# A change to a kernel

A Trainium2 kernel in Tile. Each change is traced through the code before it is run; then its result is given, and at the end why.

## The inputs

From the reference program:

~~~python
D_MODEL = 1024
BATCH = 1
SEQ = 256
DEPTH = 2
N_MIXERS = 2
N_RWKV_LAYERS = (DEPTH + 1) // 2
N_DSA_LAYERS = DEPTH // 2
N_META = 16
D_FF = 2816
NORM_EPS = 1e-6
HEAD_DIM = 64
ROPE_DIM = HEAD_DIM // 4
ROPE_THETA = 500000.0
RWKV_HEADS = D_MODEL // HEAD_DIM
D_DECAY_LORA = 64
D_AAA_LORA = 64
D_GATE_LORA = 160
RWKV_LN_EPS = 64e-5
ATT_HEADS = D_MODEL // HEAD_DIM
ATT_KV_HEADS = 4
ATT_GROUP = ATT_HEADS // ATT_KV_HEADS
IDX_HEADS = 8
IDX_DIM = 64
TOPK_MAX = 256
Q_BLOCK = 128
ATT_Q_W = ATT_HEADS * HEAD_DIM
ATT_KV_W = ATT_KV_HEADS * HEAD_DIM
IDX_Q_W = IDX_HEADS * IDX_DIM
ATT_SPLITS = (ATT_Q_W, ATT_Q_W + ATT_KV_W, ATT_Q_W + 2 * ATT_KV_W,
              ATT_Q_W + 2 * ATT_KV_W + IDX_Q_W, ATT_Q_W + 2 * ATT_KV_W + IDX_Q_W + IDX_DIM)
ATT_IN_W = ATT_Q_W + 2 * ATT_KV_W + IDX_Q_W + IDX_DIM + IDX_HEADS
DEPTH_2 = 1
RET_HEADS = 4
RET_DV = D_MODEL // RET_HEADS
RET_DK = RET_DV // 2
RET_CHUNK = 128
SC_WIDTH = D_MODEL
CONV_WIDTH = 3
NSA_DH = 64
WINDOW = 512
def setup_inputs(seed=0):
    out = dict(first_inputs(seed))
    for name, value in second_inputs(seed + 1).items():
        if name != "x":
            out[name + "_2"] = value
    return out
def setup_inputs(seed=0):
    import zlib
    import numpy as np
    out = dict(_drawn_inputs(seed))
    spreads = {}
    factors = {'rk_w1': 2.879,
     'rk_w2': 3.019,
     'rk_k_k': 2.696,
     'at_q_g': 8.0,
     'at_k_g': 8.0,
     'attn_norm_w_2': 3.171,
     'ret_norm_w_2': 39.097,
     'nsa_cmp_pos_2': 200.0,
     'ffn_norm_w_2': 15.925,
     'final_norm_w_2': 20.354,
     'nsa_cmp_w1_2': 3.472,
     'nsa_cmp_w2_2': 3.124}
    for name, (base, spread) in spreads.items():
        noise = np.random.default_rng([zlib.crc32(name.encode()), seed]).standard_normal(out[name].shape)
        drawn = base * np.exp(spread * noise) if base else spread * noise
        out[name] = __import__('jax').numpy.asarray(drawn.astype(out[name].dtype))
    for name, factor in factors.items():
        out[name] = (out[name] * factor).astype(out[name].dtype)
    return out
~~~

## The kernel

This version passes the check below. Parts that the changes do not touch are left out, as marked.

~~~python
import math
from contextlib import ExitStack
import numpy as np
import concourse.bass as bass
import concourse.bacc as bacc
import concourse.tile as tile
from concourse import mybir
F32 = mybir.dt.float32
F32R = mybir.dt.float32r
I32 = mybir.dt.int32
AF = mybir.ActivationFunctionType
OP = mybir.AluOpType
AX = mybir.AxisListType
PSUM = bass.MemoryType.PSUM
D = 1024
T = 272
S = 256
M0 = 16
FF = 2816
KC = 8
NEG = -1e30
CDEC = math.exp(-0.5)
def constants():
# ... lines 24 to 28 left out
    hsel = np.zeros((128, 4, 32), f)
    back = np.zeros((128, 4, 128), f)
# ... lines 31 to 60 left out
    ed = np.concatenate([np.tile(np.eye(64), (1, 2)), np.zeros((64, 128))], 0)
    out["c_dsa"] = np.concatenate([np.tile(c64, (2, 1)), np.tile(s64, (2, 1)), r128, dup, ca, cb, ed], 1).astype(f)
    theta = 10000.0 ** (-np.linspace(0.0, 1.0, 64))
    ang = np.arange(S)[:, None] * theta[None, :]
    cr = np.tile(np.cos(ang).T, (2, 1)); sr = np.tile(np.sin(ang).T, (2, 1))
# ... lines 66 to 84 left out
class Program:
    BT = 16
    HT = 8
    def __init__(self, nc, n_blocks, debug=()):
# ... lines 89 to 93 left out
        dt = lambda n, s, kind="ExternalInput": nc.dram_tensor(n, s, F32, kind=kind).ap()
# ... lines 95 to 104 left out
        scratch = lambda n, s: nc.dram_tensor(n, s, F32, kind="Internal").ap()
        self.d_blk, self.d_blk4 = scratch("blk", (128, 1024)), scratch("blk4", (16, 256))
        self.d_inv, self.d_inv4 = scratch("inv", (2, 128, 1024)), scratch("inv4", (16, 256))
    VECS = (
# ... lines 109 to 113 left out
    def n_vecs(self):
        n = 0
        for name, c in self.VECS:
            self.vec_names[name] = n
            n += c
        return n
    def v(self, name, c=0, rows=slice(0, 128)):
        i = self.vec_names[name] + c
        return self.vecs[rows, i:i + 1]
    def open_stream(self):
        self.cur = None
        self.pos = self.rot = self.fetched = 0
        self.blocks = {}
        self.q = self.nc.sync
        self.turn = self.on_pool = 0
    def load(self, n=1):
        for _ in range(n):
            b = self.fetched
            if b >= self.d_w.shape[0]:
                return
            self.fetched += 1
            raw = self.p_raw.tile([128, self.BT * 128], F32, name="raw", tag="raw", bufs=self.RAW)
            w = self.HT * 128 if b == 0 else self.BT * 128
            for o in range(0, self.BT * 128, w):
                self.q.dma_start(out=raw[:, o:o + w], in_=self.d_w[b, :, o:o + w])
            self.blocks[b] = raw
    def half(self, specs):
# ... lines 141 to 152 left out
        hi = self.p_spl.tile([128, self.HT, 128], F32R, name="whi", tag="whi", bufs=self.SPL)
        lo = self.p_spl.tile([128, self.HT, 128], F32R, name="wlo", tag="wlo", bufs=self.SPL)
# ... lines 155 to 163 left out
    def mm3(self, p, w, i, x, first, last):
        hi, lo = w
        nc = self.nc
        nc.tensor.matmul(p, hi[:, i], x[0], start=first, stop=False)
        nc.tensor.matmul(p, hi[:, i], x[1], start=False, stop=False)
        nc.tensor.matmul(p, lo[:, i], x[0], start=False, stop=last)
    def ps(self, name="mm"):
        return self.p_ps.tile([128, 512], F32, name="ps_" + name, tag=name, bufs={"mm": 4, "ax": 3, "po": 1}[name])
    def gemm(self, specs, X, N):
        p = self.ps()
        w = self.half(specs)
        for k in range(len(specs)):
            self.mm3(p[:, :N], w, k, X[k], k == 0, k == len(specs) - 1)
        return p[:, :N]
    def col(self, name, lead, m, n=KC, k0=0, cols=None, rows=None):
        cols = cols if cols is not None else (m * 128, 128)
        if rows is not None:
            return [(name, lead, rows[k], cols) for k in range(n)]
        return [(name, lead, ((k0 + k) * 128, 128), cols) for k in range(n)]
    def t(self, shape=None, dt=F32, bufs=None, name="t"):
        shape = shape or [128, T]
        return self.p_tmp.tile(shape, dt, name=name, tag="t", bufs=bufs or self.TMP)
    def lab(self, n):
        pass
    def dump(self, name, ap):
        if name in self.debug:
            shape = tuple(ap.shape)
            d = self.nc.dram_tensor("dbg_" + name, shape, F32, kind="ExternalOutput").ap()
            self.nc.sync.dma_start(out=d, in_=ap)
            self.dumps.append("dbg_" + name)
    def rsqrt(self, ms, y, t):
        v = self.nc.vector
        v.tensor_scalar(t.bitcast(I32), ms.bitcast(I32), 1, None, op0=OP.arith_shift_right)
        v.tensor_scalar(y.bitcast(I32), t.bitcast(I32), -1, 0x5F3759DF, op0=OP.mult, op1=OP.add)
        for _ in range(3):
            v.tensor_mul(t, y, y)
            v.scalar_tensor_tensor(t, t, -0.5, ms, op0=OP.mult, op1=OP.mult)
            v.scalar_tensor_tensor(y, t, 1.5, y, op0=OP.add, op1=OP.mult)
    def split_x(self, hi, lo, src, scale=1.0):
        nc = self.nc
        nc.scalar.activation(hi, src, AF.Copy, scale=scale)
        if isinstance(scale, float) and scale == 1.0:
            nc.vector.tensor_sub(lo, src, hi.bitcast(F32))
        else:
            nc.vector.scalar_tensor_tensor(lo, src, scale, hi.bitcast(F32), op0=OP.mult, op1=OP.subtract)
    def x_tiles(self):
        X = []
        self.xt = []
        for i in range(2):
            hi = self.p_x.tile([128, 4, T], F32R, name=f"xh{i}", tag=f"xh{i}")
            lo = self.p_x.tile([128, 4, T], F32R, name=f"xl{i}", tag=f"xl{i}")
            self.xt += [hi, lo]
            for c in range(4):
                X.append((hi[:, c], lo[:, c]))
        return X
    def rsqrt_pool(self, ms, y, t):
        g = self.nc.gpsimd
        g.tensor_scalar(y.bitcast(I32), ms.bitcast(I32), -0.5, 1597463007.0, op0=OP.mult, op1=OP.add)
        for _ in range(3):
            g.tensor_mul(t, y, y)
            g.tensor_mul(t, t, ms)
            g.tensor_scalar(t, t, -0.5, 1.5, op0=OP.mult, op1=OP.add)
            g.tensor_mul(y, y, t)
    def sumsq(self, t0, copy=True, act=False):
        nc = self.nc
        A, G, PE = nc.scalar, nc.gpsimd, nc.tensor
# ... lines 230 to 244 left out
        p = self.ps("ax")
# ... lines 246 to 248 left out
        r = [self.p_x.tile([128, 4], F32, name=x, tag=x, bufs=2)[:, :nb] for x in ("rms", "rt", "rtm")]
# ... lines 250 to 252 left out
        p = self.ps("ax")
# ... lines 254 to 264 left out
        y = self.p_x.tile([128, T], F32, name="rstd", tag="rstd", bufs=1)[:, :n]
        A.activation(y, p[:, :n], AF.Copy)
        return y
    def norm_x(self, g, t0, act=False):
        n = T - t0
        X = [(a[:, :n], b[:, :n]) for a, b in self.x_tiles()]
        for c in range(KC):
            self.split_x(X[c][0], X[c][1], self.h[c][:, t0:], self.v(g, c))
        return X, self.sumsq(t0, act=act)
    def ffn(self, layer, idx, g, t0=0):
        nc = self.nc
        n = T - t0
        with ExitStack() as es:
            P = es.enter_context(self.tc.tile_pool(name="ffn", bufs=1))
            X, rstd = self.norm_x(g, t0, (layer, idx) == (0, 0))
            H = []
            for j in range(22):
# ... lines 282 to 288 left out
                hh = P.tile([128, n], F32R, name=f"hh{j}")
                hl = P.tile([128, n], F32R, name=f"hl{j}")
# ... lines 291 to 304 left out
    def rwkv(self):
        nc, tc = self.nc, self.tc
        V, A, G, PE = nc.vector, nc.scalar, nc.gpsimd, nc.tensor
        es = ExitStack()
        P0 = es.enter_context(tc.tile_pool(name="rk0", bufs=1))
        half = lambda name: [P0.tile([128, 4, T], F32, name=f"{name}{i}", tag=f"{name}{i}") for i in range(2)]
        sig, aa, kk, kr = (half(x) for x in ("sig", "aa", "kk", "kr"))
        sg, sgb = P0.tile([128, T], F32, name="sg"), P0.tile([128, T], F32, name="sgb")
        cw = P0.tile([128, 528], F32, name="c_wkv")
# ... lines 314 to 316 left out
        omx = P0.tile([128, 48], F32, name="omx")
# ... lines 318 to 320 left out
        hb = P0.tile([128, 32], F32, name="hb")
# ... lines 322 to 324 left out
        hn = [P0.tile([128, 320], F32, name=f"hn{c}", tag=f"hv{c}") for c in range(KC)]
        rstd = self.sumsq(0, False, True)
# ... lines 327 to 329 left out
        def mixed(i, c):
            x = self.t(name="xm")
            V.scalar_tensor_tensor(x, dh[c], self.v(f"mix{i}", c), hn[c][:, 1:T + 1], op0=OP.mult, op1=OP.add)
            return x
        def head_rsqrt(squares, op, a, b):
            blk = [(o, min(o, T - 128)) for o in range(0, T, 128)]
            ps = self.ps("ax")
# ... lines 337 to 344 left out
            ps = self.ps("ax")
# ... lines 346 to 351 left out
        def mixed_x(i, tag):
            X = self.x_tiles()
            tmp = [P0.tile([128, 4, T], F32, name="xm", tag=f"{tag}{hf}") for hf in range(2)]
# ... lines 355 to 367 left out
        with ExitStack() as e1:
            P1 = e1.enter_context(tc.tile_pool(name="rk1", bufs=1))
            sm = P1.tile([128, 4096], F32, name="sm")
# ... lines 371 to 375 left out
            for c in range(KC):
                d = P1.tile([128, T], F32, name=f"dh{c}")
                (G if c % 2 else V).tensor_sub(d, hn[c][:, :T], hn[c][:, 1:T + 1])
                dh.append(d)
            pl = self.ps("ax")
# ... lines 381 to 387 left out
            X = mixed_x(2, "rr")
            for m in range(8):
                for o, arr in ((0, sig), (64, aa)):
                    p = self.ps("ax")
# ... lines 392 to 394 left out
            p1, p2 = self.ps("po"), self.ps("mm")
# ... lines 396 to 403 left out
            for hf in range(2):
                cs = P0.tile([128, 4, T], F32, name="cs", tag=f"gg{hf}")
# ... lines 406 to 412 left out
        P2 = es.enter_context(tc.tile_pool(name="rk2", bufs=1))
        CH = [(c * 64, 64) for c in range(4)] + [(256, 16)]
        own = lambda par: slice(64 * par, 64 * par + 64)
        W, LK, PC, N, N4, AR = [], [], [], [], [], []
        lk4 = self.p_x.tile([128, 2, 4, 2, 16], F32, name="lk4", tag="rstd")
        LK4 = [lk4[:, hf] for hf in range(2)]
        gmb = gmask.rearrange("p (a s) -> p a s", a=2)
        for hf in range(2):
            self.lab(f"k{hf}")
            w = P2.tile([128, 4, 2, 2, T], F32, name=f"W{hf}", tag=f"W{hf}")
            lk = P2.tile([128, 4, 4, 2, 64], F32, name=f"LK{hf}")
            pc = P2.tile([128, 4, 4], F32, name=f"PC{hf}")
# ... lines 425 to 427 left out
            pi = P0.tile([128, 4, T], F32, name="pi", tag=f"rr{hf}")
# ... lines 429 to 433 left out
            SQ = []
            for q in range(4):
# ... lines 436 to 438 left out
                A.activation(pp(kk, m), p, AF.Copy, scale=self.v("k_k", m))
                sq = self.t(name="kk2")
                A.activation(sq, pp(kk, m), AF.Square)
                SQ.append(sq)
                f = self.t(name="kf")
                A.activation(f, pp(aa, m), AF.Identity, scale=hb[:, 16 + m:17 + m], bias=hb[:, 24 + m:25 + m])
# ... lines 445 to 452 left out
            for q in range(4):
                p = self.ps("ax")
                PE.matmul(p[:, :T], self.back[0:8, q], inv, start=True, stop=True)
                for par in range(2):
                    r = own(par)
# ... lines 458 to 462 left out
            n = P0.tile([128, 4, 256], F32, name=f"N{hf}", tag=f"kk{hf}")
            n4 = P2.tile([128, 4, 16], F32, name="Ne", tag=f"Ne{hf}")
# ... lines 465 to 467 left out
                p = self.ps("ax")
# ... lines 469 to 473 left out
            p = self.ps("ax")
# ... lines 475 to 478 left out
            for par in range(2):
                r = slice(64 * par, 64 * par + 16)
                V.tensor_mul(n4[r], p[r, 0:64].rearrange("p (q s) -> p q s", q=4), gmb[r, None, 0, 0:16].to_broadcast([16, 4, 16]))
            self.lab("dma")
# ... lines 483 to 496 left out
        nbt = self.p_raw.tile([128, 2, 32, 32], F32, name="nb", tag="raw", bufs=self.RAW)
# ... lines 498 to 516 left out
        X = mixed_x(0, "rr")
# ... lines 518 to 521 left out
        for hf in range(2):
            w, lk, lk4 = W[hf], LK[hf], LK4[hf]
            ar = P0.tile([128, 4, T], F32, name=f"AR{hf}", tag=f"sig{hf}")
# ... lines 525 to 532 left out
            for q in range(4):
                for par in range(2):
                    r, ro = own(par), own(1 - par)
                    p = self.ps("mm").rearrange("p (c a s) -> p c a s", c=4, a=2)
                    for c in range(4):
                        PE.matmul(p[:, c], lk[r, q, c].rearrange("p o s -> p (o s)"), w[r, q, par, :, c * 64:c * 64 + 64], start=True, stop=True)
                    V.tensor_mul(ar[r, q, 0:256].rearrange("p (c s) -> p c s", c=4), p[r, :, 1], gmb[r, None, 1].to_broadcast([64, 4, 64]))
                    o = w[ro, q, par, :, 0:256].rearrange("p a (c s) -> p c a s", c=4)
                    if par:
                        V.tensor_mul(o, p[ro], gmb[ro, None].to_broadcast([64, 4, 2, 64]))
                    else:
                        A.activation(o, p[ro], AF.Copy)
                        G.tensor_mul(o, o, gmb[ro, None].to_broadcast([64, 4, 2, 64]))
            p4 = [self.ps("mm")[:, 0:128].rearrange("p (q a s) -> p q a s", q=4, a=2) for _ in range(2)]
            for par in range(2):
                for q in range(4):
                    for o in range(2):
                        PE.matmul(p4[par][64 * o:64 * o + 16, q], lk4[own(par), q, o], w[own(par), q, par, :, 256:], start=True, stop=True)
                r, ro = (slice(64 * o, 64 * o + 16) for o in (par, 1 - par))
                V.tensor_mul(ar[r, :, 256:], p4[par][r, :, 1], gmb[r, None, 1, 0:16].to_broadcast([16, 4, 16]))
                V.tensor_mul(w[ro, :, par, :, 256:], p4[par][ro], gmb[ro, None, :, 0:16].to_broadcast([16, 4, 2, 16]))
        self.lab("invback")
        XI, TI = [], []
        for hf in range(2):
            xi = P0.tile([128, 4, 256], F32, name=f"X{hf}", tag=f"aa{hf}")
            xe = P2.tile([128, 4, 16], F32, name="Xe", tag=f"Ne{hf}")
            ti = P0.tile([128, 4, 4, 2, 32], F32, name=f"T{hf}", tag=f"kr{hf}")
# ... lines 560 to 573 left out
        X = mixed_x(3, "gg")
        self.lab("v")
        vv = [P0.tile([128, 320], F32, name=f"vv{m}", tag=f"hv{m}") for m in range(8)]
# ... lines 577 to 582 left out
        gw = self.p_raw.tile([128, 1280], F32, name="gw", tag="raw", bufs=self.RAW)
        nc.sync.dma_start(out=gw, in_=self.d_small[:, 4096:5376])
        gg = half("gg")
        def bonus(hf):
            self.lab("bonus")
            for m in range(4 * hf, 4 * hf + 4):
                p = self.ps("po")
                PE.matmul(p[:, :T], self.bones, pp(rr, m), start=True, stop=True)
                V.tensor_mul(pp(rr, m), vv[m][:, :T], p[:, :T])
        def gate(hf):
            self.lab("g2")
            for m in range(4 * hf, 4 * hf + 4):
                p = self.ps("po")
                r = slice(32 * (m % 4), 32 * (m % 4) + 32)
                PE.matmul(p[:, :T], gw[:, m * 128:(m + 1) * 128], sg, start=True, stop=False)
                PE.matmul(p[:, :T], gw[r, 1024 + m // 4 * 128:1024 + m // 4 * 128 + 128], sgb[r], start=False, stop=True)
                V.scalar_tensor_tensor(pp(rr, m), pp(rr, m), self.v("lnx_b", m), p[:, :T], op0=OP.add, op1=OP.mult)
                A.activation(pp(gg, m), p[:, :T], AF.Copy, scale=self.v("lnx_g", m))
        self.lab("bkt")
        for hf in range(2):
            for q in range(4):
                l4 = LK[hf][:, q].rearrange("p c o s -> p c (o s)")
                p = self.ps("ax")
# ... lines 606 to 608 left out
        vt = self.p_raw.tile([128, 4, 2, 4, 64], F32, name="vt", tag="raw", bufs=self.RAW)
        vt4 = [self.t([128, 4, 64], name="vt4") for _ in range(2)]
        VT = [[vt[:, c, hf] for hf in range(2)] for c in range(4)] + [vt4]
        def values(hf):
            self.lab("vt")
            for c in range(5):
                p = self.ps("ax")
                for q in range(4):
                    for par in range(2):
                        PE.matmul(p[own(1 - par), q * 64:(q + 1) * 64], vv[hf * 4 + q][:, c * 64:c * 64 + 64],
                                  centre[:, 64 * par:64 * par + 64], start=True, stop=True)
                A.activation(VT[c][hf], p[:, 0:256].rearrange("p (q i) -> p q i", q=4), AF.Copy)
        def blocks(hf):
            self.lab("l64")
            n, xi, ti = N[hf], XI[hf][0], TI[hf]
            z = self.p_x.tile([128, 4, 4, 64], F32, name="z", tag=f"xl{hf}")
            G.memset(z, 0.0)
            for q2 in range(2):
                pz = self.ps("ax")[:, 0:512].rearrange("p (q c r s) -> p q c r s", q=2, c=4, r=2)
                qs = slice(2 * q2, 2 * q2 + 2)
                for q in range(2):
                    for c in range(4):
                        PE.matmul(pz[0:32, q, c], n[:, 2 * q2 + q, c * 64 + 32:c * 64 + 64], ti[:, 2 * q2 + q, c], start=True, stop=True)
                A.copy(z[32:64, qs, :, 0:32], pz[0:32, :, :, 0])
                V.tensor_copy(z[96:128, qs, :, 32:64], pz[0:32, :, :, 1])
            px = self.ps("ax")[:, 0:512].rearrange("p (q c s) -> p q c s", q=4, c=4)
            for q in range(4):
                for c in range(4):
                    PE.matmul(px[0:64, q, c], z[:, q, c], xi[:, q, c * 64 + 32:c * 64 + 64], start=True, stop=True)
            for par in range(2):
                (A.copy, V.tensor_copy)[par](xi[64 * par:64 * par + 32, :, 0:256].rearrange("p q (c s) -> p q c s", c=4)[:, :, :, 32:64],
                                             px[32 * par:32 * par + 32])
        mvs, uvs = {}, {}
        def states(hf):
            mvs[hf] = P0.tile([128, 2, 4, 2, 64], F32, name="mv", tag=f"kk{hf}")
            uvs[hf] = P0.tile([128, 2, 4, 2, 64], F32, name="uv", tag=f"kr{hf}")
            for par in range(2):
                G.memset(mvs[hf][own(par), 0, :, par], 0.0)
        qi = lambda p: p[:, 0:256].rearrange("p (q i) -> p q i", q=4)
        YP, MS = {}, {}
        def chunk(c, hf):
            self.lab("scan")
            t0, cl = CH[c]
            tag = ("mm", "ax")[hf]
            w, bk, ar, (xi, xe), pc = W[hf], LK[hf].rearrange("p q c o s -> p q (c o s)"), AR[hf], XI[hf], PC[hf]
            mv, nxt, uv = mvs[hf][:, c % 2], mvs[hf][:, 1 - c % 2], uvs[hf][:, c % 2]
            tt = slice(t0, t0 + cl)
            last = c == 4
            for par in range(2):
                ro = own(1 - par)
                V.tensor_copy(mv[ro, :, par], VT[c][hf][ro])
                G.tensor_copy(uv[ro, :, par], VT[c][hf][ro])
            p = self.ps(tag)
            for q in range(4):
                for par in range(2):
                    PE.matmul(p[64 * par:64 * par + cl, q * 64:(q + 1) * 64], w[:, q, par, 0, tt], mv[:, q, par], start=True, stop=True)
            rh = self.t([128, 256], name="rh")
            if last:
                for par in range(2):
                    r = slice(64 * par, 64 * par + cl)
                    A.activation(rh[r], p[r, 0:256], AF.Copy)
            else:
                A.activation(rh, p[:, 0:256], AF.Copy)
            p = self.ps(tag)
            for q in range(4):
                for par in range(2):
                    r = slice(64 * par, 64 * par + cl)
                    PE.matmul(p[r, q * 64:(q + 1) * 64], (xe[r, q] if last else xi[r, q, tt]), rh[r, q * 64:(q + 1) * 64], start=True, stop=True)
            for par in range(2):
                r = slice(64 * par, 64 * par + cl)
                (V.tensor_copy if par else A.copy)(uv[r, :, par], qi(p)[r])
            if not last:
                p = self.ps(tag)
                for q in range(4):
                    for par in range(2):
                        PE.matmul(p[own(par), q * 64:(q + 1) * 64], bk[:, q, c * 128 + 64 * par:c * 128 + 64 * par + 64],
                                  uv[:, q, par], start=True, stop=True)
                for par in range(2):
                    r = own(par)
                    pcb = pc[r, :, c:c + 1].to_broadcast([64, 4, 64])
                    if c == 0:
                        V.tensor_mul(nxt[r, :, par], qi(p)[r], pcb)
                    else:
                        V.tensor_add(nxt[r, :, par], qi(p)[r], mv[r, :, par])
                        V.tensor_mul(nxt[r, :, par], nxt[r, :, par], pcb)
            p = self.ps(tag)
            for q in range(4):
                for par in range(2):
                    rc = slice(64 * par, 64 * par + cl)
                    o = p[own(par), q * cl:(q + 1) * cl]
                    PE.matmul(o, mv[:, q, par], w[:, q, par, 1, tt], start=True, stop=False)
                    PE.matmul(o, uv[rc, q, par], ar[rc, q, tt], start=False, stop=True)
            YP[c, hf] = p[:, 0:4 * cl].rearrange("p (q s) -> p q s", q=4)
        def squares(c, hf):
            self.lab("gn")
            t0, cl = CH[c]
            if c in (0, 3):
                MS[hf] = self.t(name="ms")
            p = YP[c, hf]
            sq = self.t([128, 4, cl], name="y2")
            A.activation(sq, p, AF.Square)
            g = gg[hf][:, :, t0:t0 + cl]
            V.tensor_mul(g, p, g)
            p = self.ps(("mm", "ax")[hf])
            for q in range(4):
                PE.matmul(p[0:8, 0:cl], self.hsel[:, q, 0:8], sq[:, q], start=q == 0, stop=q == 3)
            o = t0 - (192 if c > 2 else 0)
            V.tensor_scalar(MS[hf][0:8, o:o + cl], p[0:8, 0:cl], 1.0 / 64, 64e-5, op0=OP.mult, op1=OP.add)
        def normed(t0, n, hf):
            self.lab("gn2")
            y, t = (self.t(name="nr")[0:8, :n] for _ in range(2))
            self.rsqrt(MS[hf][0:8, :n], y, t)
            k = 4 if n <= 128 else 2
            for q in range(0, 4, k):
                p = self.ps("po")
                for i in range(k):
                    PE.matmul(p[:, i * n:(i + 1) * n], self.back[0:8, q + i], y, start=True, stop=True)
                at = lambda x: x[:, q:q + k, t0:t0 + n]
                g = at(gg[hf])
                V.tensor_mul(g, g, p[:, 0:k * n].rearrange("p (q s) -> p q s", q=k))
                (V if q else G).tensor_add(g, g, at(rr[hf]))
                self.split_x(at(xt[2 * hf]), at(xt[2 * hf + 1]), g)
        def way_out(hf):
            self.lab("wo")
            for m in range(0, 8, 2):
                w = self.half([x for i in range(2) for x in self.col("rk_w_o", 0, m + i, n=4, k0=4 * hf)])
                for i in range(2):
                    p = self.ps()[:, :T]
                    for k in range(4):
                        self.mm3(p, w, 4 * i + k, X[4 * hf + k], k == 0, k == 3)
                    V.tensor_add(self.h[m + i], self.h[m + i], p)
        values(0)
        blocks(0)
        states(0)
        chunk(0, 0)
        values(1)
        bonus(0)
        chunk(1, 0)
        blocks(1)
        states(1)
        X = self.x_tiles()
        xt = self.xt
        gate(0)
        chunk(2, 0)
        squares(0, 0)
        chunk(0, 1)
        squares(1, 0)
        chunk(3, 0)
        squares(2, 0)
        normed(0, 192, 0)
        chunk(1, 1)
        bonus(1)
        chunk(4, 0)
        squares(3, 0)
        squares(4, 0)
        gate(1)
        normed(192, 80, 0)
        chunk(2, 1)
        squares(0, 1)
        squares(1, 1)
        chunk(3, 1)
        squares(2, 1)
        normed(0, 192, 1)
        chunk(4, 1)
        squares(3, 1)
        squares(4, 1)
        normed(192, 80, 1)
        way_out(0)
        way_out(1)
        es.close()
    def dsa(self):
        nc, tc = self.nc, self.tc
        V, A, G, PE = nc.vector, nc.scalar, nc.gpsimd, nc.tensor
        es = ExitStack()
        P = es.enter_context(tc.tile_pool(name="dsa", bufs=1))
        ck = P.tile([128, 1344], F32, name="c_dsa")
# ... lines 785 to 788 left out
        for g in ("q_g", "k_g"):
            tab[g] = (P.tile([128, T], F32, name="C" + g), P.tile([128, 128], F32, name="R" + g))
            V.tensor_scalar(tab[g][0], C, self.v(g), None, op0=OP.mult)
            V.tensor_scalar(tab[g][1], R, self.v(g), None, op0=OP.mult)
        X, rstd = self.norm_x("g11", 0)
        XQ = [(a[:, M0:], b[:, M0:]) for a, b in X]
        rq = rstd[:, M0:]
        NK = (144, 272)
        def rope(out, x, rmat, cos, sin, n, tag="ax"):
            p = self.ps(tag)
            PE.matmul(p[:, :n], rmat, x, start=True, stop=True)
            t1, t2 = self.t(name="r1")[:, :n], self.t(name="r2")[:, :n]
            G.tensor_mul(t1, x, cos)
            V.tensor_mul(t2, p[:, :n], sin)
            (V if tag == "ax" else G).tensor_add(out, t1, t2)
        qi = [P.tile([128, S], F32, name=f"qi{m}") for m in range(4)]
        kiw = P.tile([128, T], F32, name="kiw")
        p = self.gemm(self.col("at_w_in", 0, 0, cols=(2048, 72)), X, T)
        V.tensor_mul(kiw, p, rstd)
        ki = P.tile([128, T], F32, name="ki")
        pa, pb = self.ps("ax"), self.ps("ax")
# ... lines 810 to 815 left out
        wi = P.tile([128, 2, 8], F32, name="wi")
        p = self.ps("ax")
# ... lines 818 to 825 left out
        sc = [P.tile([128, NK[c]], F32, name=f"sc{c}") for c in range(2)]
        for hd in range(8):
            r = slice(64 * (hd % 2), 64 * (hd % 2) + 64)
            for c in range(2):
                p = self.ps("ax")
                PE.matmul(p[:, :NK[c]], qi[hd // 2][r, c * 128:(c + 1) * 128], ki[r, :NK[c]], start=True, stop=True)
                rl = self.t(name="rl")[:, :NK[c]]
                A.activation(rl, p[:, :NK[c]], AF.Relu)
                V.scalar_tensor_tensor(sc[c], rl, wi[:, c, hd:hd + 1], cau[c] if hd == 0 else sc[c], op0=OP.mult, op1=OP.add)
        self.on_pool = 0.5
        kr = [P.tile([128, T], F32, name=f"kr{m}") for m in range(2)]
        vt = [P.tile([w, 256], F32, name=f"vt{i}") for i, w in enumerate((16, 128, 128))]
        ps = self.ps("ax")
        for m in range(2):
            p = self.gemm(self.col("at_w_in", 0, 0, cols=(1024 + 128 * m, 128)), X, T)
            x = P.tile([128, T], F32, name=f"ks{m}")
            V.tensor_mul(x, p, rstd)
            sq = self.t(name="k2")
            A.activation(sq, x, AF.Square)
            PE.matmul(ps[0:4, :T], self.hsel[:, m, 0:4], sq, start=m == 0, stop=m == 1)
            rope(kr[m], x, tab["k_g"][1], tab["k_g"][0], Sn, T)
        ms, iv = self.t(name="ms")[0:4], self.t(name="iv")[0:4]
        V.tensor_scalar(ms, ps[0:4, :T], 1.0 / 64, 1e-6, op0=OP.mult, op1=OP.add)
        self.rsqrt(ms, iv, self.t(name="rs")[0:4])
        for m in range(2):
            p = self.ps("ax")
            PE.matmul(p[:, :T], self.back[0:4, m], iv, start=True, stop=True)
            V.tensor_mul(kr[m], kr[m], p[:, :T])
        for m in range(2):
            p = self.gemm(self.col("at_w_in", 0, 0, cols=(1280 + 128 * m, 128)), X, T)
            x = self.t(name="vs")
            V.tensor_mul(x, p, rstd)
            for i, (o, w) in enumerate(((0, 16), (16, 128), (144, 128))):
                p2 = self.ps("ax")
# ... lines 860 to 862 left out
        qr = [P.tile([128, S], F32, name=f"qr{t}") for t in range(8)]
        heads = [(8 * (t // 4) + t % 4, 8 * (t // 4) + 4 + t % 4) for t in range(8)]
        feats = [tuple(range(a * 64, a * 64 + 64)) + tuple(range(b * 64, b * 64 + 64)) for a, b in heads]
        vm = P.tile([128, 256], F32, name="vm")
# ... lines 867 to 869 left out
        p0s = [P.tile([128, 4, 32], F32, name=f"p0{i}") for i in range(2)]
        for i in range(2):
            G.memset(p0s[i], 0.0)
        def query(t, pq, tag):
            p = self.gemm(self.col("at_w_in", 0, 0, cols=feats[t]), XQ, S)
            x = self.t(name="qs")[:, :S]
            V.tensor_mul(x, p, rq)
            sq = self.t(name="q2")[:, :S]
            A.activation(sq, x, AF.Square)
            for c in range(2):
                PE.matmul(pq[:, c * 8 + 2 * (t % 4):c * 8 + 2 * (t % 4) + 2], sq[:, c * 128:(c + 1) * 128], self.hsel[:, 0, 0:2],
                          start=True, stop=True)
            rope(qr[t], x, tab["q_g"][1], tab["q_g"][0][:, M0:], Sn[:, M0:], S, tag)
        def scales(m, pq):
            qs = P.tile([128, 2, 16], F32, name=f"qsc{m}")
            q1, q2 = P.tile([128, 16], F32, name=f"qa{m}"), P.tile([128, 16], F32, name=f"qb{m}")
            V.tensor_scalar(q1, pq[:, 0:16], 1.0, 64e-6, op0=OP.mult, op1=OP.add)
            self.rsqrt_pool(q1, qs[:, 0], q2)
            G.tensor_scalar(qs[:, 1], qs[:, 0], -1.0, None, op0=OP.mult)
            return qs
        OH = [(P.tile([128, 4, S], F32R, name=f"oh{m}"), P.tile([128, 4, S], F32R, name=f"ol{m}")) for m in range(2)]
        def weights(it, qs, m, c, hf):
            r = slice(64 * hf, 64 * hf + 64)
            nk = NK[c]
            E = P.tile([128, 4, T], F32, name="e", tag="e", bufs=2)[:, :, :nk]
            x1 = P.tile([128, 4, 4], F32, name="x1", tag="x1", bufs=2)
            for q in range(4):
                col = c * 8 + 2 * q + hf
                p = self.ps("ax")
# ... lines 899 to 908 left out
        def values(E, p0, m, c, hf, po):
            r = slice(64 * hf, 64 * hf + 64)
            g = 2 * m + hf
            p = self.ps("ax")
            PE.transpose(p[:, 0:128], p0.rearrange("p q n -> p (q n)"), self.eye_f)
            pt = P.tile([128, 512], F32, name="pt", tag="pt", bufs=3)
            V.tensor_mul(pt.rearrange("p (q t) -> p q t", q=4), p[:, None, 0:128].to_broadcast([128, 4, 128]),
                         self.own4[:, :, None].to_broadcast([128, 4, 128]))
            PE.matmul(po[r], vm[:, g * 64:g * 64 + 64], pt, start=True, stop=False)
            for b in range(1 + c):
                p = self.ps("ax")
                for q in range(4):
                    PE.transpose(p[:, q * 128:(q + 1) * 128], E[:, q, 16 + 128 * b:144 + 128 * b], self.eye_f)
                pt = P.tile([128, 512], F32, name="pt", tag="pt", bufs=3)
                (V.tensor_copy if b else A.copy)(pt, p)
                PE.matmul(po[r], vt[1 + b][:, g * 64:g * 64 + 64], pt, start=False, stop=b == c)
            if hf:
                oh, ol = (x[:, :, c * 128:(c + 1) * 128] for x in OH[m])
                po4 = po.rearrange("p (q t) -> p q t", q=4)
                A.activation(oh, po4, AF.Copy)
                V.tensor_sub(ol, po4, oh.bitcast(F32))
        def way_out(m, j):
            w = self.half([x for i in range(2) for x in self.col("at_w_o", 0, j + i, n=4, rows=feats[4 * m:4 * m + 4])])
            for i in range(2):
                p = self.ps()[:, :S]
                for k in range(4):
                    self.mm3(p, w, 4 * i + k, (OH[m][0][:, k], OH[m][1][:, k]), k == 0, k == 3)
                V.tensor_add(self.h[j + i][:, M0:], self.h[j + i][:, M0:], p)
        units = [(m, c, hf) for m in range(2) for c in range(2) for hf in range(2)]
        ahead = po = None
        pq = self.ps("po")
        for t in range(4):
# ... lines 941 to 944 left out
        for c in range(2):
            self.dump(f"sc{c}", sc[c])
            m8 = P.tile([128, 8], F32, name=f"m8{c}")
# ... lines 948 to 950 left out
            b = P.tile([128, NK[c]], F32, name=f"mb{c}")
# ... lines 952 to 961 left out
                    po = self.ps("po")
# ... lines 963 to 973 left out
    def mixer(self):
        nc, tc = self.nc, self.tc
        V, A, G, PE = nc.vector, nc.scalar, nc.gpsimd, nc.tensor
        es = ExitStack()
        P = es.enter_context(tc.tile_pool(name="mix", bufs=1))
        X, rstd = self.norm_x("attn2", M0)
        zin = lambda o: self.gemm(self.col("w_in_2", 0, 0, cols=o if len(o) > 2 else o), X, S)
        O_RQ, O_RK, O_RV, O_RG, O_SB, O_SC, O_SX, O_NQ, O_KV, O_NG, O_MG = np.cumsum(
            [0, 512, 512, 1024, 1024, 1024, 1024, 1024, 1024, 1536, 48]).tolist()
        kc = P.tile([128, 4, 16], F32, name="kc")
        vc = P.tile([128, 4, 64], F32, name="vc")
        cn = P.tile([128, 418], F32, name="c_nsa")
# ... lines 986 to 1012 left out
        cpos = P.tile([128, 32], F32, name="cpos")
        nc.sync.dma_start(out=cpos, in_=self.d_cpos)
        for kv in range(2):
            w1 = []
            for i in range(2):
                w = P.tile([128, 8, 256], F32, name="cw1", tag=(("yh", "yl"), ("on", "mg"))[kv][i])
                nc.sync.dma_start(out=w, in_=self.d_cmp1[kv, :, 2048 * i:2048 * i + 2048].rearrange("p (k m) -> p k m", m=256))
                w1 += [w[:, k] for k in range(8)]
            cat = [P.tile([128, 2, S], F32, name="cat", tag="e", bufs=self.EB) for _ in range(2)]
# ... lines 1022 to 1028 left out
            rhs = [P.tile([128, 8, 62], F32, name="crhs", tag="e", bufs=self.EB) for _ in range(2)]
# ... lines 1030 to 1036 left out
            gl = P.tile([128, 2, 4, 32], F32, name="gl", tag="gl", bufs=2)
            V.memset(gl, 0.0)
            for hm in range(2):
                p = self.ps("ax")
# ... lines 1041 to 1054 left out
            p = self.ps("ax")
# ... lines 1056 to 1060 left out
            else:
                g4 = [P.tile([128, 4, 128], F32, name="g4", tag="e", bufs=self.EB) for _ in range(2)]
# ... lines 1063 to 1071 left out
        nq = [P2.tile([128, S], F32, name=f"nq{t}") for t in range(8)]
        heads = [(8 * (t // 4) + t % 4, 8 * (t // 4) + 4 + t % 4) for t in range(8)]
        ksw = [P2.tile([128, 2, S], F32, name=f"ksw{m}") for m in range(2)]
# ... lines 1075 to 1078 left out
        vsw = [[P2.tile([128, 256], F32, name=f"vsw{b}{c}") for c in range(2)] for b in range(2)]
# ... lines 1080 to 1084 left out
        A.activation(gs, gs, AF.Tanh, scale=0.5)
        V.tensor_scalar(gs, gs, 0.5, 0.5, op0=OP.mult, op1=OP.add)
        gt = P2.tile([128, 2, 48], F32, name="gt")
        p = self.ps("ax")
# ... lines 1089 to 1096 left out
        ON = []
        p0s = [P.tile([128, 4, 32], F32, name=f"p0{i}") for i in range(2)]
        for i in range(2):
            V.memset(p0s[i], 0.0)
        OH = [(P.tile([128, 4, S], F32R, name=f"oh{m}"), P.tile([128, 4, S], F32R, name=f"ol{m}")) for m in range(2)]
        def weights(it, m, c, hf):
# ... lines 1103 to 1105 left out
            x1 = P.tile([128, 3, 3, 4], F32, name="x1", tag="x1", bufs=2)
            E = []
            for q in range(4):
                p = self.ps("ax")
                p2 = p[:, 0:2 * nk].rearrange("p (b k) -> p b k", b=2)
                PE.matmul(p2, nq[m * 4 + q][r, c * 128:(c + 1) * 128], ksw[m][r, :, 0:nk], start=True, stop=True)
                e = P.tile([128, 2, S], F32, name="e", tag="e", bufs=self.EB)[:, :, 0:nk]
# ... lines 1113 to 1118 left out
            p = self.ps("ax")
            for q in range(4):
                PE.matmul(p[:, q * 16:q * 16 + 16], nq[m * 4 + q][r, c * 128:(c + 1) * 128], kc[r, g], start=True, stop=True)
            s1 = P.tile([128, 4, 16], F32, name="s1", tag="s1", bufs=2)
# ... lines 1123 to 1137 left out
        def values(E, p0, m, c, hf, po):
            r = slice(64 * hf, 64 * hf + 64)
            g = 2 * m + hf
            first = True
            for b in range(2):
                for kb in range(c + 1):
                    p = self.ps("ax")
                    for q in range(4):
                        PE.transpose(p[:, q * 128:(q + 1) * 128], E[q][:, b, kb * 128:(kb + 1) * 128], self.eye_f)
                    pt = P.tile([128, 512], F32, name="pt", tag="pt", bufs=3)
                    (A.copy if (b + kb) % 2 else V.tensor_copy)(pt, p)
                    PE.matmul(po[r], vsw[b][kb][:, g * 64:g * 64 + 64], pt, start=first, stop=False)
                    first = False
            p = self.ps("ax")
            PE.transpose(p[:, 0:128], p0.rearrange("p q n -> p (q n)"), self.eye_f)
            pt0 = P.tile([128, 4, 128], F32, name="pt0", tag="pt", bufs=3)
            V.tensor_mul(pt0, p[:, None, 0:128].to_broadcast([128, 4, 128]), own[:, :, None].to_broadcast([128, 4, 128]))
            PE.matmul(po[r], vc[:, g], pt0.rearrange("p q t -> p (q t)"), start=False, stop=True)
            if hf:
                oh, ol = (x[:, :, c * 128:(c + 1) * 128] for x in OH[m])
                po4 = po.rearrange("p (q t) -> p q t", q=4)
                A.activation(oh, po4, AF.Copy)
                V.tensor_sub(ol, po4, oh.bitcast(F32))
        units = [(m, c, hf) for m in range(2) for c in range(2) for hf in range(2)]
        ahead = None
        po = None
# ... lines 1164 to 1168 left out
                    po = self.ps("po")
# ... lines 1170 to 1174 left out
        cr = P.tile([128, 1664], F32, name="c_ret")
# ... lines 1176 to 1179 left out
        for b, o in ((0, O_RQ), (1, O_RK)):
            for h in range(4):
# ... lines 1182 to 1187 left out
                y = P.tile([128, S], F32, name=f"rqk{b}{h}")
# ... lines 1189 to 1192 left out
        rv = [[P.tile([128, 512], F32, name=f"rv{j}{c}") for c in range(2)] for j in range(2)]
        for j in range(2):
            tok_gemm(O_RV + 512 * j, 512, rv[j])
        ONR = []
        mv = P.tile([128, 8, 2], F32, name="rmv")
        ont = P.tile([128, 8, 256], F32, name="on", tag="on")
        for h in range(4):
# ... lines 1200 to 1210 left out
            for c in range(2):
                p = self.ps("mm")
                bs = P.tile([128, 6], F32, name="bs", tag="bs", bufs=4)
# ... lines 1214 to 1221 left out
        va, iv, tv = (P.tile([128, 8], F32, name=x) for x in ("rva", "riv", "rtv"))
# ... lines 1223 to 1227 left out
        ysh = P.tile([128, 8, S], F32R, name="ysh", tag="yh")
        ysl = P.tile([128, 8, S], F32R, name="ysl", tag="yl")
        YS = [(ysh[:, m], ysl[:, m]) for m in range(8)]
# ... lines 1231 to 1247 left out
        mgt = P.tile([128, 8, S], F32, name="mg", tag="mg")
        mg = [mgt[:, m] for m in range(8)]
        nrows = [tuple(h * 64 + d for h in heads[t] for d in range(64)) for t in range(8)]
        def way_out(b, name, Y, rows=None):
            for m in range(8):
                pg = zin((O_MG + 1024 * b + 128 * m, 128))
                z = self.t(name="gz")[:, :S]
                V.tensor_mul(z, pg, rstd)
                A.activation(z, z, AF.Tanh, scale=0.5)
                py = self.gemm(self.col(name, 0, m, rows=rows), Y, S)
                if b == 1:
                    V.scalar_tensor_tensor(mg[m], z, 1.0, py, op0=OP.add, op1=OP.mult)
                else:
                    V.scalar_tensor_tensor(z, z, 1.0, py, op0=OP.add, op1=OP.mult)
                    G.tensor_add(mg[m], mg[m], z)
        way_out(1, "w_sc_out_2", YS)
        yrh = P.tile([128, 8, S], F32R, name="yrh", tag="yh")
        yrl = P.tile([128, 8, S], F32R, name="yrl", tag="yl")
        YR = [(yrh[:, m], yrl[:, m]) for m in range(8)]
# ... lines 1267 to 1284 left out
        MX = [(a[:, :S], b[:, :S]) for a, b in self.x_tiles()]
# ... lines 1286 to 1291 left out
    def conv_ffn(self):
        nc = self.nc
        V, A, G, PE = nc.vector, nc.scalar, nc.gpsimd, nc.tensor
        with ExitStack() as es:
            P = es.enter_context(self.tc.tile_pool(name="cff", bufs=1))
            X, rstd = self.norm_x("ffn2", M0)
            acc = [self.ps() for _ in range(4)]
            H = []
            for j in range(22):
# ... lines 1301 to 1312 left out
                hh = P.tile([128, S], F32R, name="hh", tag="hh", bufs=4)
                hl = P.tile([128, S], F32R, name="hl", tag="hl", bufs=4)
# ... lines 1315 to 1323 left out
    def gemm_ax(self, specs, X, N):
        self.rot = (self.rot + 1) % 4
        p = self.ps("po" if self.rot == 3 else "ax")
        w = self.half(specs)
        for k in range(len(specs)):
            self.mm3(p[:, :N], w, k, X[k], k == 0, k == len(specs) - 1)
        return p[:, :N]
    def down(self, acc, H, j):
        PE = self.nc.tensor
        w = self.half([("w_ffn_down_2", 0, (j * 128, 128), (m * 128, 128)) for m in range(8)])
        for m in range(8):
            a = acc[m // 2][:, (m % 2) * 256:(m % 2) * 256 + 256]
            hi, lo = w[0][:, m], w[1][:, m]
            f = j == 0 and m % 2 == 0
            PE.matmul(a, hi, H[j][0], start=f, stop=False, skip_group_check=True)
            PE.matmul(a, hi, H[j][1], start=False, stop=False, skip_group_check=True)
            PE.matmul(a, lo, H[j][0], start=False, stop=j == 21, skip_group_check=True)
    RAW, SPL, TMP, EB = 3, 3, 10, 8
    def build(self, upto=99):
        nc = self.nc
        with tile.TileContext(nc, schedule_with_timeline_sim=True) as tc, ExitStack() as es:
            self.tc = tc
            P = lambda name, **k: es.enter_context(tc.tile_pool(name=name, bufs=1, **k))
# ... lines 1347 to 1349 left out
            self.vecs = pc.tile([128, nv], F32, name="vecs")
            h = pc.tile([128, KC, T], F32, name="h")
            self.h = [h[:, c] for c in range(KC)]
            res = pc.tile([128, 1156], F32, name="res")
# ... lines 1354 to 1378 left out
    def arrays(self, inp):
# ... lines 1380 to 1399 left out
        vec.update(q_g=np.tile(f["at_q_g"][0], 2), k_g=np.tile(f["at_k_g"][0], 2), attn2=f["attn_norm_w_2"][0],
# ... lines 1401 to 1421 left out
N_BLOCKS = 260
def kernel(**inputs):
    from concourse.bass_utils import run_bass_kernel_spmd
    nc = bacc.Bacc("TRN2", target_bir_lowering=False, num_devices=1)
    prog = Program(nc, N_BLOCKS).build()
    r = run_bass_kernel_spmd(nc, [prog.arrays(inputs)], core_ids=[0])
    o = np.asarray(r.results[0]["out_t"])
    return np.ascontiguousarray(o.transpose(2, 1, 0).reshape(1, S, D))
~~~

## The check

Each version is built for the chip and then run in the instruction-level simulator with its race detector on. The run must end, and the outputs must be finite and agree with the reference within bounds. A version can fail by a data race, a semaphore race, a deadlock, NaN or inf, wrong values, a read of memory that it has not written, or a refusal by the build. The simulator fills memory that was never written with NaN and refuses most reads of bytes that still belong to an earlier tile. Tile gives a tile its slot at its first write; tiles of one tag take their slots in the order in which the code first writes them, while other ready work may be reordered; a deadlock over slots is found when the kernel is built.

## Change 1, to the kernel above

~~~diff
--- before.py
+++ after.py
@@ -592,7 +592,7 @@
         def gate(hf):
             self.lab("g2")
             for m in range(4 * hf, 4 * hf + 4):
-                p = self.ps("po")
+                p = self.ps(("ax", "po")[m % 2])
                 r = slice(32 * (m % 4), 32 * (m % 4) + 32)
                 PE.matmul(p[:, :T], gw[:, m * 128:(m + 1) * 128], sg, start=True, stop=False)
                 PE.matmul(p[:, :T], gw[r, 1024 + m // 4 * 128:1024 + m // 4 * 128 + 128], sgb[r], start=False, stop=True)
@@ -656,7 +656,7 @@
             last = c == 4
             for par in range(2):
                 ro = own(1 - par)
-                V.tensor_copy(mv[ro, :, par], VT[c][hf][ro])
+                A.copy(mv[ro, :, par], VT[c][hf][ro])
                 G.tensor_copy(uv[ro, :, par], VT[c][hf][ro])
             p = self.ps(tag)
             for q in range(4):
@@ -739,38 +739,38 @@
                     V.tensor_add(self.h[m + i], self.h[m + i], p)
         values(0)
         blocks(0)
+        values(1)
         states(0)
-        chunk(0, 0)
-        values(1)
-        bonus(0)
-        chunk(1, 0)
         blocks(1)
         states(1)
+        chunk(0, 0)
         X = self.x_tiles()
         xt = self.xt
+        bonus(0)
+        chunk(0, 1)
         gate(0)
+        chunk(1, 0)
+        bonus(1)
+        chunk(1, 1)
+        gate(1)
         chunk(2, 0)
         squares(0, 0)
-        chunk(0, 1)
         squares(1, 0)
+        squares(0, 1)
+        chunk(2, 1)
+        squares(2, 0)
         chunk(3, 0)
-        squares(2, 0)
+        squares(1, 1)
+        squares(3, 0)
+        chunk(4, 0)
         normed(0, 192, 0)
-        chunk(1, 1)
-        bonus(1)
-        chunk(4, 0)
-        squares(3, 0)
         squares(4, 0)
-        gate(1)
-        normed(192, 80, 0)
-        chunk(2, 1)
-        squares(0, 1)
-        squares(1, 1)
         chunk(3, 1)
         squares(2, 1)
-        normed(0, 192, 1)
+        normed(192, 80, 0)
         chunk(4, 1)
         squares(3, 1)
+        normed(0, 192, 1)
         squares(4, 1)
         normed(192, 80, 1)
         way_out(0)
~~~

### Trace

1. Hunks in order.
 - `gate`: the PSUM tag is now `("ax", "po")[m % 2]`, so even m takes a slot of `ax` (3) and odd m takes `po` (1).
 - `chunk`: the copy of `VT` into `mv[ro, :, par]` moves from VectorE to ScalarE.
 - Call order: `values(1)`, `blocks(1)` and `states(1)` come before the first chunk. Chunks of both halves alternate. The `squares` and `normed` calls are moved. This touches tags `mm`, `ax`, `po` and `t`, the `kk`/`kr` tiles, and the Python dictionaries `YP` and `MS`.

2. Gate tags. Each gate tile is written by two matmuls, read by `V.scalar_tensor_tensor` and `A.activation`, and is then free. At gate(0), `ax` holds YP[0,1] only, so two slots are free. At gate(1), `ax` holds YP[0,1] and YP[1,1], so one is free, enough for m=4 and then m=6 in turn. All `ax` tiles are [128, 512] F32, which is one bank, and `p[:, :T]` fits. No blockage.

3. ScalarE copy. Source and destination are SBUF F32, 64 partitions starting at 0 or 64. The Trainium skill lists plain copy among ScalarE's operations and has the engine writing SBUF. Tile makes the semaphores between this writer and the matmuls reading `mv[:, q, par]`. Legal.

4. Do the moved `states` calls overwrite something still needed? `mv` takes tag `kk{hf}`, formerly `N{hf}`, and `uv` takes `kr{hf}`, formerly `T{hf}`. The last readers of those, `n, xi, ti = N[hf], XI[hf][0], TI[hf]`, are in `blocks(hf)`, which still precedes `states(hf)` for both halves. `X = self.x_tiles()` still follows `blocks(1)`, whose `z` used tag `xl1`. Closed.

5. Gate against its neighbours. `gate` needs `rr` from `bonus`: bonus(0) precedes gate(0), bonus(1) precedes gate(1). `squares` needs `gg` from the gate: squares(0,0) follows gate(0), squares(0,1) follows gate(1). Closed.

6. PSUM `mm` (4 slots), half 0. After chunk(2,0), YP[0,0], YP[1,0] and YP[2,0] are live. squares(0,0) asks for the fourth, and then slot 0 frees. Inside chunk(2,0) two were live and its four tiles pass through two slots, each short-lived tile being consumed before two more are needed. squares(1,0), squares(2,0), chunk(3,0), squares(3,0) and chunk(4,0) hold less. No deadlock here.

7. PSUM `ax` (3 slots), half 1. After chunk(1,1) two are live, and squares(0,1) takes the third. chunk(2,1) begins with YP[1,1] live, ends with two live, and squares(1,1) takes the third. chunk(3,1) begins with YP[2,1] live, ends with two, and squares(2,1) takes the third. chunk(4,1) begins with YP[3,1]. Every request finds a slot.

8. `MS` under the new order. The lines are `if c in (0, 3):` then `MS[hf] = self.t(name="ms")`, and the write is `MS[hf][0:8, o:o + cl]` with `o = t0 - (192 if c > 2 else 0)`. For half 0: squares(0,0) makes tile A and writes columns 0:64, squares(1,0) writes 64:128, squares(2,0) writes 128:192. Before the change, `normed(0, 192, 0)` came next and read A. Now squares(3,0) comes first: c=3, so `MS[0]` becomes a new tile B, with o = 192 − 192 = 0, and columns 0:64 are written.

9. Does `normed(0, 192, 0)` still find A? It executes `self.rsqrt(MS[hf][0:8, :n], y, t)` with n=192, and looks up `MS[0]` at call time, hence B. Its first instruction, `v.tensor_scalar(t.bitcast(I32), ms.bitcast(I32), 1, ...)`, reads columns 0:192 of B. Written so far: 0:64. squares(4,0) comes after in the code and would write 64:80 only; columns 80:192 are never written by anyone. B sits in a rotating slot of tag `t`, which `rh`, `y2` and other temporaries used before, so columns 64:192 are another tile's bytes or unwritten. Followed to a failure.

10. Half 1: squares(0,1), (1,1), (2,1), then chunk(4,1), squares(3,1), then `normed(0, 192, 1)`. The same replacement occurs, so the same bad read.

11. Could a slot deadlock over tag `t` (TMP 10) come at build first? Live long: two `vt4` tiles to chunk 4, and the `MS` tiles of both halves. The rest (`rh`, `y2`, `nr`) are consumed shortly after. A is released after its last write. At most about eight are needed, so none is seen. Lookahead of ready work only reorders what the dependencies allow and cannot supply the missing columns.

12. Weighing. The PSUM, engine and tile-reuse changes close. The `MS[0]` read by `normed(0, 192, 0)` is certain on every schedule, since the tile identity is fixed as the code is traced. Wrong scales would also follow, but the refused read of columns 64:192 is met first. Forecast: the version fails by a read of memory that was not written or still belongs to an earlier tile.

Verdict before the run: it reads memory that it has not written, or goes out of bounds (chance of passing: 2 in 100).

### Result

The version read memory that it had not written, or went out of bounds.

~~~text
RuntimeError: Attempt to read data for sbuf tensor ms_4945 (id: 541) accessed memory that's potentially conflicting with
  - y2_4796 (line 185, 
~~~

## Trying a fix

Steps 8 to 10 found this fault. The message's ms_4945 is likely the second `MS[0]` tile, and y2_4796 the earlier `squares` temporary whose slot of tag `t` it took. The message is cut after line 185. Half 1 repeats the slip in its own calls.

~~~diff
--- before.py
+++ after.py
@@ -762,7 +762,7 @@
         chunk(3, 0)
         squares(1, 1)
+        normed(0, 192, 0)
         squares(3, 0)
         chunk(4, 0)
-        normed(0, 192, 0)
         squares(4, 0)
         chunk(3, 1)
@@ -770,6 +770,6 @@
         normed(192, 80, 0)
         chunk(4, 1)
+        normed(0, 192, 1)
         squares(3, 1)
-        normed(0, 192, 1)
         squares(4, 1)
         normed(192, 80, 1)
~~~

Each `normed(0, 192, hf)` now reads the tile whose columns 0:192 chunks 0 to 2 wrote; the later one reads 0:80, written by chunks 3 and 4. Tag `t` needs two `vt4`, two or three `ms` and a few temporaries, under ten. In `mm` and `ax` at most one more chunk result waits, and `normed` uses only `po`. A second fault hidden behind the first is the remaining risk, and a small one. Chance of passing: 90 in 100.

The patched version passed the check.

The pass confirms the cause; the patched version was not run on a chip. The patch cures the fault in both halves but gives up the change's placing of `squares(3, hf)` ahead of `normed(0, 192, hf)`, and in half 0 also that of `chunk(4, 0)` ahead of it; the rest of the change stays. By the code, storing the two `ms` tiles of a half under separate keys in `MS`, with each `normed` call reading its own key, would also mend it and keep that placing; this was not run. The half 1 swap was not tested alone.

## Why change 1 failed

The rule comes from the code: `MS[hf]` is looked up when `normed` is called, and `squares` replaces it at `if c in (0, 3):`. A reader that finds the first tile by this lookup must therefore be called before the rebinding. In the starting kernel the call order protected these lines, since `normed(0, 192, hf)` came before `squares(3, hf)`.

By the code a chip would be harmed (not run): tokens 64 to 191 would be scaled from stale bytes, and tokens 0 to 63 from chunk 3's squares.

The trace in hindsight. The forecast was right, and steps 8 and 9 decided it.

Step 1 is false in "Chunks of both halves alternate": the last hunk leaves `chunk(3, 0)` and `chunk(4, 0)` with no half 1 chunk between them. Nothing rests on it.

Step 11's "about eight" is an estimate. The failing version got as far as a refused read, so its build had found no deadlock over slots, and the patched version ran to its end. The stale owner, left general in step 9, was a `y2` tile.

To carry over. When calls are reordered around a Python name that is rebound to a new tile under a condition, replay the calls in the new order and check which tile each reader gets and which of its columns have been written.
